# Re-pacing of the expert-choice work interleaved with the hidden-layer units: `pace`, and the step counts of `choose_tensor` and `choose_scalar`

A Trainium2 kernel in raw Bass, reviewed for correctness before it was run.

## The reference

~~~python
import jax, jax.numpy as jnp
from jax import lax
import numpy as np
D_MODEL = 1024
BATCH = 1
SEQ = 512
DEPTH = 1
MIX_WIDTH = D_MODEL
RET_HEADS = 4
RET_DK = MIX_WIDTH // (2 * RET_HEADS)
RET_DV = MIX_WIDTH // (2 * RET_HEADS)
RET_WIDTH = RET_HEADS * RET_DV
RET_CHUNK = 128
DIFF_HEADS = 4
DIFF_DQK = MIX_WIDTH // (4 * DIFF_HEADS)
DIFF_DV = 2 * DIFF_DQK
DIFF_WIDTH = DIFF_HEADS * DIFF_DV
Q_BLOCK = 128
IN_SPLITS = [RET_HEADS * RET_DK, RET_HEADS * RET_DK, RET_WIDTH, RET_WIDTH,
             DIFF_HEADS * 2 * DIFF_DQK, DIFF_HEADS * 2 * DIFF_DQK, DIFF_WIDTH]
IN_COLS = sum(IN_SPLITS)
IN_OFFSETS = [int(o) for o in np.cumsum(IN_SPLITS)[:-1]]
PEER_HEADS = 8
PEER_TOPK = 16
N_KEYS = 128
N_EXPERTS = N_KEYS * N_KEYS
PEER_DQ = 256
PEER_TOKEN_BLOCK = 128
RMS_EPS = 1e-6
NEG_INF = -1e30
def rmsnorm(x, g=None):
    xf = x.astype(jnp.float32)
    y = xf * lax.rsqrt(jnp.mean(xf * xf, axis=-1, keepdims=True) + RMS_EPS)
    if g is not None:
        y = y * g.astype(jnp.float32)
    return y.astype(x.dtype)
def lambda_init(layer_idx):
    return 0.8 - 0.6 * float(np.exp(-0.3 * layer_idx))
def retention(q, k, v):
    B, T, H, dk = q.shape
    dv = v.shape[-1]
    C = RET_CHUNK
    N = T // C
    log_gamma = jnp.log1p(-jnp.exp2(-5.0 - jnp.arange(H, dtype=jnp.float32)))
    def chunks(a):
        return a.astype(jnp.float32).reshape(B, N, C, H, a.shape[-1]).transpose(1, 0, 3, 2, 4)
    qc, kc, vc = chunks(q), chunks(k) * (dk ** -0.5), chunks(v)
    idx = jnp.arange(C, dtype=jnp.float32)
    rel = idx[:, None] - idx[None, :]
    intra = jnp.where(rel >= 0, jnp.exp(log_gamma[:, None, None] * jnp.maximum(rel, 0.0)), 0.0)
    cross = jnp.exp(log_gamma[:, None] * (idx + 1.0))
    kdec = jnp.exp(log_gamma[:, None] * (C - 1.0 - idx))
    cdec = jnp.exp(log_gamma * C)
    def step(S, inp):
        qi, ki, vi = inp
        o = jnp.einsum('bhij,bhjv->bhiv', jnp.einsum('bhid,bhjd->bhij', qi, ki) * intra[None], vi)
        o = o + jnp.einsum('bhid,bhdv->bhiv', qi, S) * cross[None, :, :, None]
        S = S * cdec[None, :, None, None] + jnp.einsum('bhjd,bhjv->bhdv', ki * kdec[None, :, :, None], vi)
        return S, o
    S0 = jnp.zeros((B, H, dk, dv), jnp.float32)
    _, o = lax.scan(step, S0, (qc, kc, vc))
    return o.transpose(1, 0, 3, 2, 4).reshape(B, T, H, dv)
def alibi_slopes(n_heads):
    return jnp.exp2(-8.0 * (jnp.arange(n_heads, dtype=jnp.float32) + 1.0) / n_heads)
def diff_attention(q, k, v, lam):
    B, T, H, _, d = q.shape
    dv = v.shape[-1]
    C = Q_BLOCK
    N = T // C
    qb = (q.astype(jnp.float32) * (d ** -0.5)).reshape(B, N, C, H, 2, d).transpose(1, 0, 3, 4, 2, 5)
    kt = k.astype(jnp.float32).transpose(0, 2, 3, 1, 4)
    vt = v.astype(jnp.float32).transpose(0, 2, 1, 3)
    slopes = alibi_slopes(H)
    kpos = jnp.arange(T)
    def block(args):
        qi, start = args
        qpos = start + jnp.arange(C)
        dist = (qpos[:, None] - kpos[None, :]).astype(jnp.float32)
        bias = jnp.where(dist >= 0, -slopes[:, None, None] * dist, NEG_INF)
        s = jnp.einsum('bhpid,bhpjd->bhpij', qi, kt) + bias[None, :, None]
        p = jax.nn.softmax(s, axis=-1)
        a = p[:, :, 0] - lam * p[:, :, 1]
        return jnp.einsum('bhij,bhjv->bhiv', a, vt)
    o = lax.map(block, (qb, jnp.arange(N) * C))
    return o.transpose(1, 0, 3, 2, 4).reshape(B, T, H, dv)
def peer(xn, wq, subkeys, u, v):
    B, T, D = xn.shape
    xt = xn.reshape(-1, PEER_TOKEN_BLOCK, D)
    K = PEER_TOPK
    def block(xb):
        t = xb.shape[0]
        q = (xb @ wq).reshape(t, PEER_HEADS, 2, PEER_DQ // 2)
        s = jnp.einsum('thpd,hpkd->thpk', q, subkeys).astype(jnp.float32)
        s_top, i_top = lax.top_k(s, K)
        cand = (s_top[:, :, 0, :, None] + s_top[:, :, 1, None, :]).reshape(t, PEER_HEADS, K * K)
        c_top, c_idx = lax.top_k(cand, K)
        i1 = jnp.take_along_axis(i_top[:, :, 0], c_idx // K, axis=-1)
        i2 = jnp.take_along_axis(i_top[:, :, 1], c_idx % K, axis=-1)
        e = i1 * N_KEYS + i2
        g = jax.nn.softmax(c_top, axis=-1)
        ue = jnp.take(u, e, axis=0)
        ve = jnp.take(v, e, axis=0)
        act = jax.nn.gelu(jnp.einsum('thkd,td->thk', ue, xb).astype(jnp.float32), approximate=False)
        return jnp.einsum('thk,thkd->td', (g * act).astype(xb.dtype), ve)
    return lax.map(block, xt).reshape(B, T, D)
def first_inputs(seed: int = 0) -> dict:
    key = jax.random.key(seed)
    ks = jax.random.split(key, 13)
    f = jnp.float32
    x = jax.random.normal(ks[0], (BATCH, SEQ, D_MODEL), f)
    norm_mix_g = 1.0 + 0.02 * jax.random.normal(ks[1], (DEPTH, D_MODEL), f)
    w_in = jax.random.normal(ks[2], (DEPTH, D_MODEL, IN_COLS), f) * D_MODEL ** -0.5
    diff_lambda = 0.1 * jax.random.normal(ks[3], (DEPTH, 4, DIFF_DQK), f)
    diff_subln_g = 1.0 + 0.02 * jax.random.normal(ks[4], (DEPTH, DIFF_DV), f)
    w_out = jax.random.normal(ks[5], (DEPTH, MIX_WIDTH, D_MODEL), f) * MIX_WIDTH ** -0.5
    norm_ffn_g = 1.0 + 0.02 * jax.random.normal(ks[6], (DEPTH, D_MODEL), f)
    peer_wq = jax.random.normal(ks[7], (DEPTH, D_MODEL, PEER_HEADS * PEER_DQ), f) * D_MODEL ** -0.5
    peer_subkeys = jax.random.normal(ks[8], (DEPTH, PEER_HEADS, 2, N_KEYS, PEER_DQ // 2), f) * (PEER_DQ // 2) ** -0.5
    peer_u = jax.random.normal(ks[9], (DEPTH, N_EXPERTS, D_MODEL), f) * D_MODEL ** -0.5
    peer_v = jax.random.normal(ks[10], (DEPTH, N_EXPERTS, D_MODEL), f) * PEER_TOPK ** -0.5
    final_norm_g = 1.0 + 0.02 * jax.random.normal(ks[11], (D_MODEL,), f)
    return {"x": x, "norm_mix_g": norm_mix_g, "w_in": w_in, "diff_lambda": diff_lambda,
            "diff_subln_g": diff_subln_g, "w_out": w_out, "norm_ffn_g": norm_ffn_g,
            "peer_wq": peer_wq, "peer_subkeys": peer_subkeys, "peer_u": peer_u,
            "peer_v": peer_v, "final_norm_g": final_norm_g}
def first_block(x, norm_mix_g, w_in, diff_lambda, diff_subln_g, w_out, norm_ffn_g,
              peer_wq, peer_subkeys, peer_u, peer_v, final_norm_g):
    B, T, D = x.shape
    for l in range(DEPTH):
        h = rmsnorm(x, norm_mix_g[l])
        proj = h @ w_in[l]
        rq, rk, rv, rg, dq, dk, dv = jnp.split(proj, IN_OFFSETS, axis=-1)
        ry = retention(rq.reshape(B, T, RET_HEADS, RET_DK), rk.reshape(B, T, RET_HEADS, RET_DK),
                       rv.reshape(B, T, RET_HEADS, RET_DV))
        ry = rmsnorm(ry).reshape(B, T, RET_WIDTH)
        ret_out = (jax.nn.silu(rg.astype(jnp.float32)) * ry).astype(x.dtype)
        li = lambda_init(l)
        lp = diff_lambda[l].astype(jnp.float32)
        lam = jnp.exp(jnp.sum(lp[0] * lp[1])) - jnp.exp(jnp.sum(lp[2] * lp[3])) + li
        dy = diff_attention(dq.reshape(B, T, DIFF_HEADS, 2, DIFF_DQK), dk.reshape(B, T, DIFF_HEADS, 2, DIFF_DQK),
                            dv.reshape(B, T, DIFF_HEADS, DIFF_DV), lam)
        diff_out = (rmsnorm(dy, diff_subln_g[l]) * (1.0 - li)).reshape(B, T, DIFF_WIDTH).astype(x.dtype)
        x = x + jnp.concatenate([ret_out, diff_out], axis=-1) @ w_out[l]
        x = x + peer(rmsnorm(x, norm_ffn_g[l]), peer_wq[l], peer_subkeys[l], peer_u[l], peer_v[l])
    return rmsnorm(x, final_norm_g)
CHUNK = 64
EPS = 1e-6
N_HEADS_A = 8
N_KV_A = 2
HEAD_DIM = 64
ROT_DIM = HEAD_DIM // 4
ROPE_THETA = 500000.0
N_IDX_HEADS = 8
IDX_DIM = 32
IDX_ROT_DIM = IDX_DIM // 4
TOPK_MAX = 256
WIDTH_A = N_HEADS_A * HEAD_DIM
POOL_WINDOWS = (2, 4, 8, 16)
N_POOL_GROUPS = 4
POOL_GROUP_DIM = 128
WIDTH_B = N_POOL_GROUPS * POOL_GROUP_DIM
N_BRANCHES = 2
SPLIT_SIZES = (
    WIDTH_A,
    N_KV_A * HEAD_DIM,
    N_KV_A * HEAD_DIM,
    N_IDX_HEADS * IDX_DIM,
    IDX_DIM,
    N_IDX_HEADS,
    WIDTH_A,
    WIDTH_B,
    WIDTH_B,
    N_BRANCHES * D_MODEL,
)
D_IN = int(sum(SPLIT_SIZES))
SPLIT_POINTS = [int(s) for s in np.cumsum(SPLIT_SIZES)[:-1]]
def rms_norm(t, g):
    tf = t.astype(jnp.float32)
    tf = tf * lax.rsqrt(jnp.mean(tf * tf, axis=-1, keepdims=True) + EPS)
    return (tf * g.astype(jnp.float32)).astype(t.dtype)
def rope_tables(positions, rot_dim):
    half = rot_dim // 2
    inv_freq = ROPE_THETA ** (-jnp.arange(half, dtype=jnp.float32) / half)
    ang = positions.astype(jnp.float32)[..., None] * inv_freq
    return jnp.cos(ang), jnp.sin(ang)
def apply_partial_rope(t, cos, sin):
    half = cos.shape[-1]
    tf = t.astype(jnp.float32)
    c = cos[:, :, None, :]
    s = sin[:, :, None, :]
    t1 = tf[..., :half]
    t2 = tf[..., half:2 * half]
    out = jnp.concatenate([t1 * c - t2 * s, t1 * s + t2 * c, tf[..., 2 * half:]], axis=-1)
    return out.astype(t.dtype)
def dsa_attention(q, k, v, qi, ki, wi, k_sel):
    B, S = q.shape[0], q.shape[1]
    n_blocks = S // Q_BLOCK
    rep = N_HEADS_A // N_KV_A
    key_chunk = jnp.arange(S) // CHUNK
    scale = HEAD_DIM ** -0.5
    def block(i):
        start = i * Q_BLOCK
        qb = lax.dynamic_slice_in_dim(q, start, Q_BLOCK, axis=1)
        qib = lax.dynamic_slice_in_dim(qi, start, Q_BLOCK, axis=1)
        wib = lax.dynamic_slice_in_dim(wi, start, Q_BLOCK, axis=1)
        q_chunk = (start + jnp.arange(Q_BLOCK)) // CHUNK
        allowed = key_chunk[None, :] <= q_chunk[:, None]
        logits = jnp.einsum('bqhd,bsd->bqhs', qib, ki)
        iscore = jnp.einsum('bqhs,bqh->bqs', jax.nn.relu(logits), wib).astype(jnp.float32)
        iscore = jnp.where(allowed[None], iscore, -jnp.inf)
        _, idx = lax.top_k(iscore, k_sel)
        valid = key_chunk[idx] <= q_chunk[None, :, None]
        kg = jax.vmap(lambda kb, ib: kb[ib])(k, idx)
        vg = jax.vmap(lambda vb, ib: vb[ib])(v, idx)
        qg = qb.reshape(B, Q_BLOCK, N_KV_A, rep, HEAD_DIM)
        s = jnp.einsum('bqgrd,bqkgd->bqgrk', qg, kg).astype(jnp.float32) * scale
        s = jnp.where(valid[:, :, None, None, :], s, -jnp.inf)
        p = jax.nn.softmax(s, axis=-1).astype(v.dtype)
        o = jnp.einsum('bqgrk,bqkgd->bqgrd', p, vg)
        return o.reshape(B, Q_BLOCK, N_HEADS_A * HEAD_DIM)
    out = lax.map(block, jnp.arange(n_blocks))
    return out.transpose(1, 0, 2, 3).reshape(B, S, N_HEADS_A * HEAD_DIM)
def multiscale_pool(u, pool_w, pool_scale):
    B, S = u.shape[0], u.shape[1]
    ug = u.astype(jnp.float32).reshape(B, S, N_POOL_GROUPS, POOL_GROUP_DIM)
    cs = jnp.cumsum(ug, axis=1)
    t = jnp.arange(S)
    outs = []
    for g, w in enumerate(POOL_WINDOWS):
        c = cs[:, :, g]
        lagged = jnp.pad(c, ((0, 0), (w, 0), (0, 0)))[:, :S]
        count = jnp.minimum(t + 1, w).astype(jnp.float32)[None, :, None]
        outs.append((c - lagged) / count - ug[:, :, g])
    pooled = jnp.stack(outs, axis=2).astype(u.dtype)
    mixed = jnp.einsum('bsgc,gcd->bsgd', pooled, pool_w)
    return mixed.reshape(B, S, WIDTH_B) * pool_scale
def second_inputs(seed: int = 0) -> dict:
    key = jax.random.key(seed)
    ks = jax.random.split(key, 13)
    f32 = jnp.float32
    x = jax.random.normal(ks[0], (BATCH, SEQ, D_MODEL), f32)
    offsets = jax.random.randint(ks[1], (BATCH, 1), 0, 100000, dtype=jnp.int32)
    positions = (jnp.arange(SEQ, dtype=jnp.int32)[None, :] + offsets).astype(jnp.int32)
    norm_g = 1.0 + 0.02 * jax.random.normal(ks[2], (DEPTH, D_MODEL), f32)
    w_in = jax.random.normal(ks[3], (DEPTH, D_MODEL, D_IN), f32) * D_MODEL ** -0.5
    merge_bias = 0.02 * jax.random.normal(ks[4], (DEPTH, N_BRANCHES, D_MODEL), f32)
    q_norm_g = 1.0 + 0.02 * jax.random.normal(ks[5], (DEPTH, HEAD_DIM), f32)
    k_norm_g = 1.0 + 0.02 * jax.random.normal(ks[6], (DEPTH, HEAD_DIM), f32)
    pool_w = jax.random.normal(ks[7], (DEPTH, N_POOL_GROUPS, POOL_GROUP_DIM, POOL_GROUP_DIM), f32) * POOL_GROUP_DIM ** -0.5
    pool_scale = 1.0 + 0.1 * jax.random.normal(ks[8], (DEPTH, WIDTH_B), f32)
    w_branch_a = jax.random.normal(ks[9], (DEPTH, WIDTH_A, D_MODEL), f32) * WIDTH_A ** -0.5
    w_branch_b = jax.random.normal(ks[10], (DEPTH, WIDTH_B, D_MODEL), f32) * WIDTH_B ** -0.5
    w_out = jax.random.normal(ks[11], (DEPTH, D_MODEL, D_MODEL), f32) * D_MODEL ** -0.5
    return {"x": x, "positions": positions, "norm_g": norm_g, "w_in": w_in,
            "merge_bias": merge_bias, "q_norm_g": q_norm_g, "k_norm_g": k_norm_g,
            "pool_w": pool_w, "pool_scale": pool_scale, "w_branch_a": w_branch_a,
            "w_branch_b": w_branch_b, "w_out": w_out}
def second_block(x, positions, norm_g, w_in, merge_bias, q_norm_g, k_norm_g, pool_w, pool_scale,
              w_branch_a, w_branch_b, w_out):
    B, S = x.shape[0], x.shape[1]
    k_sel = min(TOPK_MAX, S // 4)
    cos_a, sin_a = rope_tables(positions, ROT_DIM)
    cos_i, sin_i = rope_tables(positions, IDX_ROT_DIM)
    for layer in range(DEPTH):
        h = rms_norm(x, norm_g[layer])
        proj = h @ w_in[layer]
        q, k, v, qi, ki, wi, z_a, u_b, z_b, gates = jnp.split(proj, SPLIT_POINTS, axis=-1)
        q = q.reshape(B, S, N_HEADS_A, HEAD_DIM)
        k = k.reshape(B, S, N_KV_A, HEAD_DIM)
        v = v.reshape(B, S, N_KV_A, HEAD_DIM)
        q = apply_partial_rope(rms_norm(q, q_norm_g[layer]), cos_a, sin_a)
        k = apply_partial_rope(rms_norm(k, k_norm_g[layer]), cos_a, sin_a)
        qi = apply_partial_rope(qi.reshape(B, S, N_IDX_HEADS, IDX_DIM), cos_i, sin_i) * (IDX_DIM ** -0.5)
        ki = apply_partial_rope(ki[:, :, None, :], cos_i, sin_i)[:, :, 0, :]
        wi = wi * (N_IDX_HEADS ** -0.5)
        a = dsa_attention(q, k, v, qi, ki, wi, k_sel) * jax.nn.silu(z_a)
        b = multiscale_pool(u_b, pool_w[layer], pool_scale[layer]) * jax.nn.silu(z_b)
        g = jax.nn.sigmoid(gates.reshape(B, S, N_BRANCHES, D_MODEL) + merge_bias[layer])
        y = g[:, :, 0] * (a @ w_branch_a[layer]) + g[:, :, 1] * (b @ w_branch_b[layer])
        x = x + y @ w_out[layer]
    return x
def setup_inputs(seed=0):
    out = dict(first_inputs(seed))
    for name, value in second_inputs(seed + 1).items():
        if name != "x":
            out[name + "_2"] = value
    return out
def reference(
    x, norm_mix_g, w_in, diff_lambda, diff_subln_g, w_out, norm_ffn_g, peer_wq, peer_subkeys,
    peer_u, peer_v, final_norm_g, positions_2, norm_g_2, w_in_2, merge_bias_2, q_norm_g_2,
    k_norm_g_2, pool_w_2, pool_scale_2, w_branch_a_2, w_branch_b_2, w_out_2,
):
    x = first_block(
        x, norm_mix_g, w_in, diff_lambda, diff_subln_g, w_out, norm_ffn_g, peer_wq,
        peer_subkeys, peer_u, peer_v, final_norm_g,
    )
    return second_block(
        x, positions_2, norm_g_2, w_in_2, merge_bias_2, q_norm_g_2, k_norm_g_2, pool_w_2,
        pool_scale_2, w_branch_a_2, w_branch_b_2, w_out_2,
    )
_drawn_inputs = setup_inputs
def setup_inputs(seed=0):
    import zlib
    import numpy as np
    out = dict(_drawn_inputs(seed))
    spreads = {}
    factors = {'diff_lambda': 6.481,
     'diff_subln_g': 3.642,
     'norm_ffn_g': 3.312,
     'norm_g_2': 5.734,
     'merge_bias_2': 8.0,
     'q_norm_g_2': 8.0,
     'k_norm_g_2': 8.0}
    for name, (base, spread) in spreads.items():
        noise = np.random.default_rng([zlib.crc32(name.encode()), seed]).standard_normal(out[name].shape)
        drawn = base * np.exp(spread * noise) if base else spread * noise
        out[name] = __import__('jax').numpy.asarray(drawn.astype(out[name].dtype))
    for name, factor in factors.items():
        out[name] = (out[name] * factor).astype(out[name].dtype)
    return out
~~~

## The kernel before

This version passed the check below.

Parts that the change does not touch are left out, as marked.

~~~python
from concourse import mybir
import concourse.bass as bass
import numpy as np
F32 = mybir.dt.float32
F32R = mybir.dt.float32r
F16 = mybir.dt.float16
I32 = mybir.dt.int32
U32 = mybir.dt.uint32
ALU = mybir.AluOpType
ACT = mybir.ActivationFunctionType
AX_X = mybir.AxisListType.X
P = 128
T = 512
D = 1024
TT = T // P
KT = D // P
BANK = 512
RMS_EPS = 1e-6
NEG = -1e30
RET_HEADS, RET_D = 4, 128
DIFF_HEADS, DIFF_DQK, DIFF_DV = 4, 64, 128
LAMBDA_INIT = 0.8 - 0.6 * float(np.exp(-0.3 * 0))
PEER_HEADS, PEER_TOPK, N_KEYS = 8, 16, 128
HK = PEER_HEADS * PEER_TOPK
HP = PEER_HEADS * 2
A_HEADS, KV_HEADS, HEAD_DIM = 8, 2, 64
IDX_HEADS, IDX_DIM = 8, 32
K_SEL = min(256, T // 4)
ROPE_THETA = 500000.0
POOL_WINDOWS = (2, 4, 8, 16)
class Lane:
# ... lines 32 to 45 left out
    def settle(self, n=None):
        self.wait_ge(self.own, self.steps if n is None else n)
class Region:
    def __init__(self, nc, start):
# ... lines 50 to 55 left out
def semaphores(nc, names):
    return [nc.alloc_semaphore(name) for name in names.split()]
# ... lines 58 to 122 left out
class WeightStream:
    ROWS, RAW, PAIRS = 2, 3, 3
    BYTES = ROWS * BANK * 4 * (RAW + 2 * PAIRS)
# ... lines 126 to 133 left out
    def add(self, name, weights, columns, token_major, n_banks=4, first_row=0):
# ... lines 135 to 138 left out
        for k in range(0, tiles, rows):
            k = (k + first_row) % tiles
            before = self.multiplied_after[-1] if self.chunks else 0
            self.chunks.append((view[:, k:k + rows, :], rows, width))
            self.multiplied_after.append(before + n_banks)
# ... lines 144 to 149 left out
class Machine:
    def __init__(self, nc, dram):
# ... lines 152 to 158 left out
        self.bank = [nc.alloc_psum_tensor(f"bank{i}", [P, BANK], F32) for i in range(8)]
# ... lines 160 to 234 left out
def project_tensor(m, name, data, data_ready, banks, freed, between=None):
# ... lines 236 to 238 left out
    for c in range(g.chunk, g.end):
        weight_high, weight_low = st.part(st.high[c % st.PAIRS], c), st.part(st.low[c % st.PAIRS], c)
        pe.wait_ge(s.weights_low, c + 1)
        for i, b in enumerate(banks):
            if c == g.chunk:
                m.await_bank(b)
            for r in range(g.rows):
                k = (c - g.chunk) * g.rows + r
                if i == 0:
                    pe.wait_ge(*data_ready(k))
                part = slice(i * P, i * P + P if g.token_major else min(i * P + P, g.width))
                if g.token_major:
                    left = (high[:, k, part], low[:, k, part])
                    right = (weight_high[:, r, 0:g.width], weight_low[:, r, 0:g.width])
                    out = m.bank[b][:, 0:g.width]
                else:
                    left = (weight_high[:, r, part], weight_low[:, r, part])
                    right = (high[:, k, :], low[:, k, :])
# ... lines 257 to 286 left out
NORM_X, NORM_DIFF, NORM_RET, NORM_FFN, NORM_LAST, NORM_KV, NORM_Q = (1, 2), 3, 4, (5, 6), (7, 8, 9, 10), 11, 12
# ... lines 288 to 323 left out
DIFF_ITEMS = [(h, t) for h in range(DIFF_HEADS) for t in range(TT)]
EVICTED_ACT = {"diff_q": 0, "diff_k": 4, "diff_v": 8, "ret_q": 10, "ret_k": 12, "ret_v": 14, "ret_gate": 16}
EVICTED_DVE = {"diff_k": 0, "diff_v": 4, "ret_q": 6, "ret_k": 8, "ret_v": 10}
# ... lines 327 to 464 left out
def mixing_scalar(m, keep, b):
# ... lines 466 to 514 left out
    def head_squares(first, h):
        sums = keep.head_scale[:, 4 * first:4 * first + 16]
        for t in range(TT):
# ... lines 518 to 520 left out
            act.engine.activation(b.junk[:, :], head, ACT.Square, accum_out=sums[:, 4 * t + h:4 * t + h + 1]).then_inc(
                s.ret_squared if first else s.diff_squared, 1)
            squared[first] += 1
    def attention():
# ... lines 525 to 558 left out
    for name in ("ret_q", "ret_k", "ret_v"):
        project_scalar(m, name, lambda: next(attending, None))
        for i in (1, 3):
            out = b.token[name] if name == "ret_v" else b.feature[name]
            evict(name, i, out[:, i, :], m.bank[i][:, :])
    def retention():
# ... lines 565 to 602 left out
def mixing_vector(m, keep, b):
# ... lines 604 to 639 left out
    project_vector(m, "diff_v")
    for i in (0, 2):
        evict("diff_v", i, b.token["diff_v"][:, i, :], m.bank[i][:, :])
    dve.wait_ge(s.lambda_arrived, 16)
    for n in range(2):
        v.tensor_tensor_reduce(out=b.lambda_rows[:, 2 * n, :], in0=b.lambda_rows[:, 2 * n, :], in1=b.lambda_rows[:, 2 * n + 1, :],
                               scale=1.0, scalar=0.0, op0=ALU.mult, op1=ALU.add,
                               accum_out=b.lambda_sums[:, n:n + 1]).then_inc(s.lambda_summed, 1)
    dve.wait_ge(s.lambda_powered, 1)
    dve.step(v.tensor_tensor(b.lam, b.lambda_sums[:, 2:3], b.lambda_sums[:, 3:4], ALU.subtract))
    dve.settle()
    dve.step(v.tensor_scalar(b.lam, b.lam, LAMBDA_INIT, None, ALU.add))
    dve.wait_ge(s.subln_arrived, 16)
    lam_ready = dve.step(v.tensor_scalar(b.subln[:, :], b.subln[:, :], 1.0 - LAMBDA_INIT, None, ALU.mult))
    heads_out = []
    def score(i):
        h, t = DIFF_ITEMS[i]
        n = (t + 1) * P
        scores, (top, total, share) = b.scores[i % 3], b.weigh_columns(i)
        for half in range(2):
            dve.wait_ge(s.diff_scored, 2 * i + half + 1)
            if i >= 3:
                dve.wait_ge(s.diff_turned, i - 2)
            dve.wait_ge(s.alibi_arrived, 16)
            v.scalar_tensor_tensor(out=scores[:, half, 0:n], in0=keep.alibi[:, T - P - t * P:T],
                                   scalar=2.0 ** (-8.0 * (h + 1) / DIFF_HEADS), in1=m.bank[4 + half][:, 0:n],
                                   op0=ALU.mult, op1=ALU.add).then_inc(s.diff_biased, 1)
        dve.wait_ge(s.diff_biased, 2 * i + 2)
        dve.step(v.tensor_reduce(top, scores[:, :, 0:n], AX_X, ALU.max))
        dve.settle()
        v.tensor_scalar(top, top, -1.0, None, ALU.mult).then_inc(s.diff_negated, 1)
    def subtract(i):
        h, t = DIFF_ITEMS[i]
        n = (t + 1) * P
        scores, (top, total, share) = b.scores[i % 3], b.weigh_columns(i)
        dve.wait_ge(s.diff_powered, 2 * i + 2)
        dve.step(v.reciprocal(share, total))
        dve.settle()
        dve.step(v.tensor_scalar(share[:, 1:2], share[:, 1:2], b.lam, None, ALU.mult))
        dve.settle()
        dve.step(v.tensor_scalar(scores[:, 1, 0:n], scores[:, 1, 0:n], share[:, 1:2], None, ALU.mult))
        dve.settle()
        v.scalar_tensor_tensor(out=scores[:, 0, 0:n], in0=scores[:, 0, 0:n], scalar=share[:, 0:1], in1=scores[:, 1, 0:n],
                               op0=ALU.mult, op1=ALU.subtract).then_inc(s.diff_softmaxed, 1)
    def scale_heads(first, nth, factor):
        sums, scratch, scale = (keep.head_scale[:, 32 * n + 4 * first:32 * n + 4 * first + 16] for n in range(3))
        dve.wait_ge(s.ret_squared if first else s.diff_squared, 16)
        dve.step(rms_vector(m, nth, sums, scratch, scale, P))
        dve.settle()
        for t in range(TT):
            for h in range(4):
                head = b.mix[:, t, (first + h) * P:(first + h) * P + P]
                v.scalar_tensor_tensor(out=head, in0=head, scalar=scale[:, 4 * t + h:4 * t + h + 1], in1=factor(h, t),
                                       op0=ALU.mult, op1=ALU.mult).then_inc(s.head_scaled, 1)
            yield
    def attention():
        for i in range(len(DIFF_ITEMS) + 3):
            if i < len(DIFF_ITEMS):
                score(i)
                yield
            if 0 <= i - 3 < len(DIFF_ITEMS) and DIFF_ITEMS[i - 3][1] == TT - 1:
                heads_out.append(i)
            if 0 <= i - 2 < len(DIFF_ITEMS):
                yield
            if 0 <= i - 1 < len(DIFF_ITEMS):
                subtract(i - 1)
                yield
        for _ in range(DIFF_HEADS):
            yield
        yield from scale_heads(0, NORM_DIFF, lambda h, t: b.subln[:, :])
    dve.settle(max(lam_ready, zeroed))
    attending = attention()
    for name in ("ret_q", "ret_k", "ret_v"):
        project_vector(m, name, lambda: next(attending, None))
        for i in (0, 2):
            out = b.token[name] if name == "ret_v" else b.feature[name]
            evict(name, i, out[:, i, :], m.bank[i][:, :])
    def retention():
        dve.wait_ge(s.diff_turned, len(DIFF_ITEMS))
        for h in range(RET_HEADS):
            for j in range(TT):
                n = (TT - j) * P
                dve.wait_ge(s.ret_scored, 4 * h + j + 1)
                if h:
                    dve.wait_ge(s.ret_multiplied, h)
                dve.wait_ge(s.decay_arrived, 16)
                v.tensor_tensor(b.ret_weights[:, j, 0:n], m.bank[4 + j % 2][:, 0:n], keep.decay[:, h * T:h * T + n],
                                ALU.mult).then_inc(s.ret_weighted, 1)
                yield
            yield
    background = attention_then_retention(attending, retention(), heads_out)
    project_vector(m, "ret_gate", lambda: (next(background, None), next(background, None)))
    for _ in background:
        pass
    def split_mix(k, bank):
        dve.wait_ge(s.turned_high, KT + k + 1)
        v.tensor_tensor(b.mix_low[:, k, :], m.bank[bank][:, :], b.mix_high[:, k, :].bitcast(F32), ALU.subtract).then_inc(s.turned_low, 1)
    for k in range(4):
        split_mix(k, 4 + k)
    def retention_rows():
        dve.wait_ge(*evicted(m, "ret_gate", 3))
        yield from scale_heads(4, NORM_RET, lambda h, t: b.token["ret_gate"][:, t, h * P:h * P + P])
        for k in range(4, 8):
            split_mix(k, k)
            yield
    background = retention_rows()
    for g in range(2):
        project_vector(m, f"w_out{g}", lambda: next(background, None))
        for t in range(TT):
            dve.wait_ge(s.multiplied, m.stream.summed(f"w_out{g}", t))
            part = x[:, t, half_of(g)]
            v.tensor_tensor(part, part, m.bank[4 * g + t][:, :], ALU.add).then_inc(s.x_added, 1)
EARLY_BANKS = (0, 1, 2, 3)
GATE_BANKS = (4, 5, 6, 7)
DENSE = TT - 1
TD = DENSE * P
GATE_CHUNK = 64
CHUNKS = TD // GATE_CHUNK
HOT = 16
TWO = 2
BLOCKS = TD // HOT
COMBINE_BANKS = (4, 5, 6, 7, 0, 1)
HALF_TILES = [(half, t) for half in range(2) for t in range(TT)]
ROWS, UNITS = 8, 16
FIRST_ROW = 10
GATE_SCALE = 2.0 ** 15
BATCH = 4
GROUP = 4
PAIR = 2
GROUPS = N_KEYS // GROUP
STEPS = N_KEYS // PAIR
U_RAW, U_PAIRS, OUTS = 4, 3, 3
CHOICE_STEPS = HP // 2 + PEER_HEADS // 2
EARLY = (N_KEYS - 12, N_KEYS - 9, N_KEYS - 7, N_KEYS - 5, N_KEYS - 3, N_KEYS - 2)
def pace(j):
    return 1 + (j % 4 == 3) if j < 64 else 2
def tile_of(i):
    return (i + 1) % TT
def rows_by(n):
    steps = STEPS - 4 - FIRST_ROW
    return min(HK, max(0, (n + 1 - FIRST_ROW) * HK // steps))
class Peer:
    def __init__(self, m, keep):
        nc = m.nc
        region = Region(nc, keep.rows_at)
        self.xn_high = region.tensor("xn_high", [P, KT, T], F32R)
        self.xn_low = region.tensor("xn_low", [P, KT, T], F32R)
        self.chosen = [region.tensor(n, [P, TD], dtype) for n, dtype in (("key1", F16), ("key2", F16), ("gate", F32))]
        region.at = keep.rows_at + 36864
        self.scores_at = region.at
        self.scores = region.tensor("scores", [P, TT, HP, N_KEYS], F32)
        after_scores = region.at
        self.u_raw_at = keep.stream_at - U_RAW * KT * P * 4
        self.subkeys = region.tensor("subkeys", [P, HP, N_KEYS], F32)
        self.query = region.tensor("query", [P, HP, T], F32)
        self.normed = region.tensor("normed_ffn", [P, TT, D], F32)
        assert region.at <= self.u_raw_at
        region = Region(nc, after_scores)
        self.work = [region.tensor(f"top_work{i}", [P, 2 * N_KEYS], F32) for i in range(2)]
        self.cand = [region.tensor(f"candidates{i}", [P, PEER_TOPK, PEER_TOPK], F32) for i in range(2)]
        self.top = region.tensor("top", [P, HP, PEER_TOPK], F32)
        self.places = region.tensor("places", [P, HP, PEER_TOPK], U32)
        self.keys = region.tensor("top_keys", [P, PEER_HEADS, 2, PEER_TOPK], F16)
        self.best = region.tensor("best", [P, PEER_HEADS, PEER_TOPK], F32)
        self.best_at = region.tensor("best_at", [P, PEER_HEADS, PEER_TOPK], U32)
        self.digit = region.tensor("digit", [P, 2, PEER_HEADS, PEER_TOPK], U32)
        self.digit_value = region.tensor("digit_value", [P, 2, PEER_HEADS, PEER_TOPK], F16)
        self.ranks = region.tensor("ranks", [P, PEER_TOPK], F16)
        self.match = region.tensor("match", [P, 2, HK, PEER_TOPK], F16)
        self.picked = region.tensor("picked", [P, 3, HK], F32)
        self.total = region.tensor("gate_total", [P, 2, PEER_HEADS], F32)
        region = Region(nc, self.scores_at)
        self.stages = [region.tensor(f"gate_stage{i}", [P, N_KEYS, GATE_CHUNK], F32) for i in range(2)]
        self.every_key = region.tensor("every_key", [P, N_KEYS, TWO], F16)
        self.parts = [region.tensor(f"gate_part{i}", [P, TD], F16) for i in range(2)]
        rows = [P, HOT // TWO, N_KEYS, TWO]
        self.hot1 = [region.tensor(f"hot1_{i}", rows, F16) for i in range(2)]
        self.hot2 = region.tensor("hot2", rows, F16)
        self.weighed = [[region.tensor(f"hot2_part{p}_{i}", rows, F16) for p in range(2)] for i in range(2)]
        at_raw, at_pairs = Region(nc, self.u_raw_at), Region(nc, keep.stream_at)
        self.u_raw = [at_raw.tensor(f"u_raw{i}", [P, KT, P], F32) for i in range(U_RAW)]
        self.u_high = [at_pairs.tensor(f"u_high{i}", [P, KT, P], F32R) for i in range(U_PAIRS)]
        self.u_low = [at_pairs.tensor(f"u_low{i}", [P, KT, P], F32R) for i in range(U_PAIRS)]
        self.hidden = [at_pairs.tensor(f"hidden{i}", [P, T], F32) for i in range(OUTS)]
        assert at_pairs.at <= keep.stream_at + WeightStream.BYTES
        hot_end = region.at
        region = Region(nc, self.scores_at)
        self.gate_in = [region.tensor(f"gate_in{i}", [P, CHUNKS, GROUP, GATE_CHUNK], F32) for i in range(2)]
        self.hidden_in = [region.tensor(f"hidden_in{i}", [P, GROUP, TD], F32) for i in range(2)]
        self.v_raw = [region.tensor(f"v_raw{i}", [P, PAIR, D], F32) for i in range(2)]
        self.row = [region.tensor(f"row{i}", [P, D], F32) for i in range(2)]
        self.values_at = region.at
        self.v_pair = [[region.tensor(f"v_{n}{i}", [P, PAIR, D], F32R) for n in ("high", "low")] for i in range(2)]
        early = [region.tensor(f"w_{n}0", [P, GROUP, TD], F32R) for n in ("high", "low")]
        self.row.append(region.tensor("row2", [P, D], F32))
        region.at = max(region.at, hot_end)
        self.unit_places = region.tensor("unit_places", [P, HK], U32)
        self.row_places = region.tensor("row_places", [P, HK], U32)
        self.row_gate = region.tensor("row_gate", [P, HK], F32)
        self.unit = region.tensor("row_unit", [P, HK], F32)
        self.row_weight = region.tensor("row_weight", [P, HK], F32)
        self.place_value = region.tensor("place_value", [P, HK], F32)
        self.place_square = region.tensor("place_square", [P, P], F32)
        self.token = region.tensor("token_number", [P, 1], F32)
        assert region.at <= self.u_raw_at
        after_xn = Region(nc, keep.rows_at)
        late = [after_xn.tensor(f"w_{n}1", [P, GROUP, TD], F32R) for n in ("high", "low")]
        self.row.append(after_xn.tensor("row3", [P, D], F32))
        assert after_xn.at <= keep.rows_at + 16384
        self.w_pair = [early, late]
        over_raw = Region(nc, self.u_raw_at)
        self.row += [over_raw.tensor(f"row{i}", [P, D], F32) for i in range(4, ROWS)]
    def rows(self, i):
        return self.cand[i % 2][:, :, :].rearrange("p a b -> p (a b)"), self.work[i % 2][:, :], self.best[:, i, :], self.best_at[:, i, :]
def query_ready(m, i):
    return (m.s.query_act if i % 2 else m.s.query_dve), i // 2 + 1
def scores_ready(m, t, g):
    return (m.s.scores_act if g % 2 else m.s.scores_dve), 2 * t + g // 2 + 1
def scores_sync(m, keep, p):
    sp, s = m.sp, m.s
    sp.wait_ge(s.multiplied, m.stream.summed("w_out1", 3))
    sp.wait_ge(s.x_added, 8)
    sp.wait_ge(s.norm_squared_act, 12)
    sp.engine.dma_start(p.subkeys[:, :, :], m.dram["subkeys"]).then_inc(s.subkeys_arrived, 16)
    for n in range(40, m.open):
        load_weights(m, n)
def scores_tensor(m, keep, p, hidden):
    pe, s = m.pe, m.s
    for k in range(KT):
        m.await_bank(k)
        for t in range(TT):
            pe.wait_ge(s.rows_scaled_act, TT + t + 1)
            pe.wait_ge(s.rows_scaled_dve, TT + t + 1)
            step = pe.engine.transpose(m.bank[k][:, t * P:t * P + P], p.normed[:, t, k * P:k * P + P], keep.ident[:, :])
        step.then_inc(s.turned, 1)
        m.bank_freed[k] = (s.turned_low, 2 * KT + k + 1)
    for g in range(4):
        project_tensor(m, f"wq{g}", (p.xn_high, p.xn_low), lambda k: (s.turned_low, 2 * KT + k + 1),
                       [(g % 2) * 4 + i for i in range(4)], lambda i: query_ready(m, 4 * g + i))
    next(hidden)
    pe.wait_ge(s.subkeys_arrived, 16)
    for t in range(TT):
        for g in range(4):
            b = (4 * t + g) % 8
            m.await_bank(b)
            pe.wait_ge(*query_ready(m, 4 * g + 2))
            pe.wait_ge(*query_ready(m, 4 * g + 3))
            for i in range(4):
                step = pe.engine.matmul(m.bank[b][:, i * P:i * P + P], p.query[:, 4 * g + i, t * P:t * P + P],
                                        p.subkeys[:, 4 * g + i, :], start=True, stop=True)
            step.then_inc(s.keys_scored, 1)
            m.bank_freed[b] = scores_ready(m, t, g)
def scores_scalar(m, keep, p, hidden):
    act, s = m.act, m.s
    halves, total, scratch, scale = small_columns(keep.norm_small)
    act.wait_ge(s.x_added, 8)
    for pair in (0, 2):
        rms_scalar(m, NORM_FFN[pair // 2], scratch[:, pair:pair + 2])
        act.wait_ge(s.norm_scale, 2 + pair // 2 + 1)
        for t in (pair, pair + 1):
            act.engine.activation(p.normed[:, t, half_of(0)], keep.x[:, t, half_of(0)], ACT.Copy,
                                  scale=scale[:, t:t + 1]).then_inc(s.rows_scaled_act, 1)
    for k in range(KT):
        act.wait_ge(s.turned, 2 * KT + k + 1)
        act.engine.activation(p.xn_high[:, k, :], m.bank[k][:, :], ACT.Copy, scale=keep.gains[1][:, k:k + 1]).then_inc(s.turned_high, 1)
    for g in range(4):
        project_scalar(m, f"wq{g}")
        for i in (1, 3):
            act.wait_ge(s.multiplied, m.stream.summed(f"wq{g}", i))
            act.engine.activation(p.query[:, 4 * g + i, :], m.bank[(g % 2) * 4 + i][:, :], ACT.Copy).then_inc(s.query_act, 1)
    next(hidden)
    for t in range(TT):
        for g in (1, 3):
            act.wait_ge(s.keys_scored, 4 * t + g + 1)
            act.engine.activation(p.scores[:, t, 4 * g:4 * g + 4, :], m.bank[(4 * t + g) % 8][:, :].rearrange("p (a k) -> p a k", a=4),
                                  ACT.Copy).then_inc(s.scores_act, 1)
def scores_vector(m, keep, p, hidden):
    dve, s = m.dve, m.s
    v = dve.engine
    halves, total, scratch, scale = small_columns(keep.norm_small)
    for pair in (0, 2):
        two = slice(pair, pair + 2)
        dve.wait_ge(s.norm_squared_act, 8 + pair + 2)
        sums = halves[:, 2 * pair:2 * pair + 4].rearrange("p (t h) -> p t h", h=2)
        dve.step(v.tensor_tensor(total[:, two], sums[:, :, 0], sums[:, :, 1], ALU.add))
        dve.settle()
        rms_vector(m, NORM_FFN[pair // 2], total[:, two], scratch[:, two], scale[:, two], D).then_inc(s.norm_scale, 1)
        dve.wait_ge(s.norm_scale, 2 + pair // 2 + 1)
        for t in (pair, pair + 1):
            v.tensor_scalar(p.normed[:, t, half_of(1)], keep.x[:, t, half_of(1)], scale[:, t:t + 1], None,
                            ALU.mult).then_inc(s.rows_scaled_dve, 1)
    for k in range(KT):
        dve.wait_ge(s.turned_high, 2 * KT + k + 1)
        v.scalar_tensor_tensor(out=p.xn_low[:, k, :], in0=m.bank[k][:, :], scalar=keep.gains[1][:, k:k + 1],
                               in1=p.xn_high[:, k, :].bitcast(F32), op0=ALU.mult, op1=ALU.subtract).then_inc(s.turned_low, 1)
    for g in range(4):
        project_vector(m, f"wq{g}")
        for i in (0, 2):
            dve.wait_ge(s.multiplied, m.stream.summed(f"wq{g}", i))
            v.tensor_copy(p.query[:, 4 * g + i, :], m.bank[(g % 2) * 4 + i][:, :]).then_inc(s.query_dve, 1)
    next(hidden)
    for t in range(TT):
        for g in (0, 2):
            dve.wait_ge(s.keys_scored, 4 * t + g + 1)
            v.tensor_copy(p.scores[:, t, 4 * g:4 * g + 4, :],
                          m.bank[(4 * t + g) % 8][:, :].rearrange("p (a k) -> p a k", a=4)).then_inc(s.scores_dve, 1)
def choose_tensor(m, keep, p):
    pe, s = m.pe, m.s
    yield
    for t in range(TT):
        for _ in range(CHOICE_STEPS + 6):
            yield
        if t < DENSE:
            b = GATE_BANKS[t % 4]
            pe.wait_ge(s.picked, t + 1)
            m.await_bank(b)
            for i in range(3):
                step = pe.engine.transpose(m.bank[b][:, i * P:i * P + P], p.picked[:, i, :], keep.ident[:, :])
            step.then_inc(s.picked_turned, 1)
            m.bank_freed[b] = (s.picked_moved, 3 * t + 3)
        yield
def choose_scalar(m, keep, p):
    act, s = m.act, m.s
    yield
    for t in range(TT):
        for _ in range(CHOICE_STEPS):
            yield
        act.wait_ge(s.gate_shifted, t + 1)
        act.engine.activation(p.picked[:, 2, :], p.picked[:, 2, :], ACT.Exp).then_inc(s.gate_powered, 1)
        for _ in range(6):
            yield
        if t < DENSE:
            b = GATE_BANKS[t % 4]
            act.wait_ge(s.picked_turned, t + 1)
            for i in range(3):
                act.engine.activation(p.chosen[i][:, t * P:t * P + P], m.bank[b][:, i * P:i * P + P], ACT.Copy).then_inc(s.picked_moved, 1)
        yield
def top_sixteen(dve, pairs):
    v = dve.engine
    first = [dve.step(v.max(top[:, 0:8], values)) for values, work, top, places in pairs]
    for n, (values, work, top, places) in enumerate(pairs):
        dve.settle(first[n])
        dve.step(v.max_index(places[:, 0:8], top[:, 0:8], values))
    rest = [dve.step(v.match_replace(work, top[:, 0:8], values, -3e38)) for values, work, top, places in pairs]
    for n, (values, work, top, places) in enumerate(pairs):
        dve.settle(rest[n])
        first[n] = dve.step(v.max(top[:, 8:16], work))
    for n, (values, work, top, places) in enumerate(pairs):
        dve.settle(first[n])
        dve.step(v.max_index(places[:, 8:16], top[:, 8:16], work))
def choose_vector(m, keep, p):
    dve, s = m.dve, m.s
    v = dve.engine
    dve.wait_ge(*scores_ready(m, TT - 1, 2))
    dve.wait_ge(*scores_ready(m, TT - 1, 3))
    yield
    for t in range(TT):
        tile = tile_of(t)
        for hp in range(0, HP, 2):
            top_sixteen(dve, [(p.scores[:, tile, hp + i, :], p.work[i][:, 0:N_KEYS], p.top[:, hp + i, :], p.places[:, hp + i, :])
                              for i in range(2)])
            yield
        dve.settle()
        dve.step(v.tensor_copy(p.keys[:, :, :, :].rearrange("p h a r -> p (h a) r"), p.places[:, :, :]))
        for h in range(0, PEER_HEADS, 2):
            for i in range(2):
                a = p.top[:, 2 * (h + i), :].unsqueeze(2).broadcast_to([P, PEER_TOPK, PEER_TOPK])
                c = p.top[:, 2 * (h + i) + 1, :].unsqueeze(1).broadcast_to([P, PEER_TOPK, PEER_TOPK])
                dve.step(v.tensor_tensor(p.cand[i][:, :, :], a, c, ALU.add))
            dve.settle()
            top_sixteen(dve, [p.rows(h), p.rows(h + 1)])
            yield
        gate = p.picked[:, 2, :].rearrange("p (h k) -> p h k", h=PEER_HEADS)
        wide = [P, PEER_HEADS, PEER_TOPK]
        dve.settle()
        dve.wait_ge(s.picked_turned, t)
        v.tensor_tensor(gate, p.best[:, :, :], p.best[:, :, 0:1].broadcast_to(wide), ALU.subtract).then_inc(s.gate_shifted, 1)
        dve.step(v.tensor_scalar(p.digit[:, 0, :, :], p.best_at[:, :, :], 4, None, ALU.logical_shift_right))
        dve.step(v.tensor_scalar(p.digit[:, 1, :, :], p.best_at[:, :, :], 15, None, ALU.bitwise_and))
        dve.settle()
        dve.step(v.tensor_copy(p.digit_value[:, :, :, :], p.digit[:, :, :, :]))
        dve.wait_ge(s.gate_powered, t + 1)
        dve.step(v.tensor_reduce(p.total[:, 0, :], gate, AX_X, ALU.add))
        dve.settle()
        dve.step(v.reciprocal(p.total[:, 1, :], p.total[:, 0, :]))
        dve.settle()
        dve.step(v.tensor_tensor(gate, gate, p.total[:, 1, :].unsqueeze(2).broadcast_to(wide), ALU.mult))
        yield
        wide = [P, 2 * HK, PEER_TOPK]
        match = p.match[:, :, :, :].rearrange("p a k r -> p (a k) r")
        if t == 0:
            dve.step(v.tensor_copy(p.ranks[:, :], keep.counting[:, 0:PEER_TOPK]))
            dve.settle()
        chosen_rank = p.digit_value[:, :, :, :].rearrange("p a h k -> p (a h k)").unsqueeze(2).broadcast_to(wide)
        dve.step(v.tensor_tensor(match, chosen_rank, p.ranks[:, :].unsqueeze(1).broadcast_to(wide), ALU.is_equal))
        dve.settle()
        yield
        for half in range(2):
            part = p.match[:, half, :, :].rearrange("p (h k) r -> p h k r", h=PEER_HEADS)
            of_rank = p.keys[:, :, half, :].unsqueeze(2).broadcast_to([P, PEER_HEADS, PEER_TOPK, PEER_TOPK])
            dve.step(v.tensor_tensor(part, part, of_rank, ALU.mult))
        dve.settle()
        yield
        n = PEER_TOPK // 2
        while n > 1:
            dve.step(v.tensor_tensor(match[:, :, 0:n], match[:, :, 0:n], match[:, :, n:2 * n], ALU.add))
            dve.settle()
            n //= 2
        yield
        both = p.picked[:, 0:2, :].rearrange("p a k -> p (a k)")
        v.tensor_tensor(both, match[:, :, 0], match[:, :, 1], ALU.add).then_inc(s.picked, 1)
        yield
        yield
        if t == DENSE:
            place_rows(m, keep, p)
        yield
def place_rows(m, keep, p):
    dve, s = m.dve, m.s
    v = dve.engine
    key1, key2, gate = (p.picked[:, i, :] for i in range(3))
    dve.wait_ge(s.picked, TT)
    dve.step(v.tensor_tensor(p.place_square[:, :], keep.ident[:, :], keep.counting[:, :], ALU.mult))
    dve.settle()
    dve.step(v.tensor_reduce(p.token[:, :], p.place_square[:, :], AX_X, ALU.add))
    dve.step(v.tensor_copy(p.row_gate[:, :], gate))
    dve.settle()
    dve.step(v.tensor_scalar(p.unit[:, :], key1, float(T), p.token[:, :], ALU.mult, ALU.add))
    dve.settle()
    dve.step(v.scalar_tensor_tensor(out=p.place_value[:, :], in0=key2, scalar=float(P * T), in1=p.unit[:, :], op0=ALU.mult, op1=ALU.add))
    dve.settle()
    v.tensor_copy(p.unit_places[:, :], p.place_value[:, :]).then_inc(s.places_ready, 1)
    dve.step(v.scalar_tensor_tensor(out=p.row_weight[:, :], in0=key1, scalar=float(N_KEYS), in1=key2, op0=ALU.mult, op1=ALU.add))
    dve.settle()
    v.tensor_copy(p.row_places[:, :], p.row_weight[:, :]).then_inc(s.places_ready, 1)
    dve.wait_ge(s.places_ready, 2)
def gates_tensor(m, keep, p):
    pe, s = m.pe, m.s
    for _ in range((1 + 4 + 3) * BATCH):
        yield
    for n in range(BLOCKS):
        for q in range(HOT // BATCH):
            b = GATE_BANKS[q % 4]
            pe.wait_ge(s.hot_parts, 2 * n + 2)
            m.await_bank(b)
            for i in range(BATCH):
                for part in range(2):
                    t, of_two = divmod(q * BATCH + i, TWO)
                    step = pe.engine.matmul(m.bank[b][:, i * P:i * P + P], p.hot1[n % 2][:, t, :, of_two],
                                            p.weighed[n % 2][part][:, t, :, of_two], start=(part == 0), stop=(part == 1))
                if i == BATCH - 1:
                    step.then_inc(s.gates_built, 1)
                    m.bank_freed[b] = (s.gates_moved, 4 * n + q + 1)
                yield
def gates_scalar(m, keep, p):
    act, s = m.act, m.s
    act.wait_ge(s.picked_turned, DENSE)
    act.wait_ge(s.places_ready, 2)
    for _ in range(1 + 4 + 3):
        yield
    for n in range(BLOCKS):
        for q in range(HOT // BATCH):
            at = n * HOT + q * BATCH
            chunk, within = at // GATE_CHUNK, at % GATE_CHUNK
            act.wait_ge(s.gates_built, 4 * n + q + 1)
            if chunk >= 2:
# ... lines 1105 to 1112 left out
def gates_vector(m, keep, p):
# ... lines 1114 to 1144 left out
    for n in range(BLOCKS):
        following = make_hot(n + 1) if n + 1 < BLOCKS else iter(())
        for q in range(HOT // BATCH):
            next(following, None)
# ... lines 1149 to 1425 left out
def outputs_added(m, half, t):
    return (m.s.v_added, DENSE * half + t) if t else (m.s.rows_added, HK)
TWO_PI = 2.0 * float(np.pi)
TURN = (6.28125, float(np.float32(1.9350051879882812e-03)), 0.0)
TURN = (TURN[0], TURN[1], TWO_PI - TURN[0] - TURN[1])
ROUND = 1.5 * 2.0 ** 23
PI_BELOW = 3.1415925
FREQS = 12
SPARE = 1.2
MADE = {"kvi": 0, "u_b": 4, "z_b": 8, "z_a": 12, "q": 16}
MOVED = (2, 4, 5, 6, 10, 11, 12, 13, 14)
TURN_KEYS, TURN_INDEX_Q, TURN_INDEX_K, TURN_Q = 0, 2, 4, 5
A_ITEMS = [(t, h) for t in range(TT) for h in range(A_HEADS)]
COLUMNS = IDX_DIM + IDX_HEADS
ROUNDS = K_SEL // 8
# ... lines 1441 to 1586 left out
def two_tensor(m, keep, w, combining):
# ... lines 1588 to 1709 left out
    for half in range(2):
        for branch in range(2):
            if half == 0:
                freed = lambda i: (s.gate_moved, 4 * branch + i + 1)
            else:
                freed = lambda i: (s.gate_opened, 8 + 4 * branch + i + 1)
            project_tensor(m, f"gate{half}{branch}", h, h_ready, range(4), freed, between(spare, mixes, attending, choosing, attending))
# ... lines 1717 to 1737 left out
def two_scalar(m, keep, w, combining):
# ... lines 1739 to 1894 left out
    for half in range(2):
        for branch in range(2):
            name = f"gate{half}{branch}"
            project_scalar(m, name, between(spare, mixes, attending, choosing, attending))
            for i in range(4):
                act.wait_ge(s.multiplied, m.stream.summed(name, i))
                if half == 0:
                    act.engine.activation(w.gate[branch][:, i, :], m.bank[i][:, :], ACT.Copy).then_inc(s.gate_moved, 1)
                else:
                    act.wait_ge(s.y_low, 4)
                    open_gate(branch, i, half, m.bank[i][:, :])
# ... lines 1906 to 1933 left out
def two_vector(m, keep, w, combining):
# ... lines 1935 to 2061 left out
    def scoring():
        for t in range(1, TT):
            n = (t + 1) * P
            total = w.bias[:, t, 0:n]
            for head in range(IDX_HEADS):
# ... lines 2067 to 2071 left out
                v.scalar_tensor_tensor(out=total, in0=w.relus[head % 2][:, 0:n], scalar=w.weight[:, t, head:head + 1],
                                       in1=total if head else w.allowed[:, T - n:T], op0=ALU.mult, op1=ALU.add).then_inc(s.index_added, 1)
                yield index_cost(t)
    chosen = [0]
# ... lines 2076 to 2277 left out
OUTPUT = "out"
def program(nc, dram):
    dram["gates"] = nc.dram_tensor("gates_scratch", [T // GATE_CHUNK, P, N_KEYS, GATE_CHUNK], F32).ap()
    dram["hidden"] = nc.dram_tensor("hidden_scratch", [N_KEYS, P, T], F32).ap()
# ... lines 2282 to 2294 left out
def kernel(**inputs):
# ... lines 2296 to 2330 left out
    for name, array in laid.items():
        array = _np.ascontiguousarray(array)
        arrays[f"in_{name}"] = array
        dram[name] = nc.dram_tensor(f"in_{name}", array.shape, _mybir.dt.from_np(array.dtype), kind="ExternalInput").ap()
    dram[OUTPUT] = nc.dram_tensor("result", (T, D), F32, kind="ExternalOutput").ap()
# ... lines 2336 to 2339 left out
~~~

## The change

The top-k choice runs as background steps between the 128 hidden units on each engine, and the gate building follows it. The new `pace` gives three background steps per two units up to unit 52, then two per unit, so that the choice ends sooner and the gate matrices start about a dozen units earlier. The transposes of the picked keys on the tensor engine and their evacuation on the scalar engine move one step closer to the vector step that produces them.

~~~diff
--- before.py
+++ after.py
@@ -771,9 +771,9 @@
 U_RAW, U_PAIRS, OUTS = 4, 3, 3
 CHOICE_STEPS = HP // 2 + PEER_HEADS // 2
 EARLY = (N_KEYS - 12, N_KEYS - 9, N_KEYS - 7, N_KEYS - 5, N_KEYS - 3, N_KEYS - 2)
 def pace(j):
-    return 1 + (j % 4 == 3) if j < 64 else 2
+    return 1 + j % 2 if j < 52 else 2
 def tile_of(i):
     return (i + 1) % TT
 def rows_by(n):
     steps = STEPS - 4 - FIRST_ROW
@@ -946,9 +946,9 @@
 def choose_tensor(m, keep, p):
     pe, s = m.pe, m.s
     yield
     for t in range(TT):
-        for _ in range(CHOICE_STEPS + 6):
+        for _ in range(CHOICE_STEPS + 5):
             yield
         if t < DENSE:
             b = GATE_BANKS[t % 4]
             pe.wait_ge(s.picked, t + 1)
@@ -965,9 +965,9 @@
         for _ in range(CHOICE_STEPS):
             yield
         act.wait_ge(s.gate_shifted, t + 1)
         act.engine.activation(p.picked[:, 2, :], p.picked[:, 2, :], ACT.Exp).then_inc(s.gate_powered, 1)
-        for _ in range(6):
+        for _ in range(5):
             yield
         if t < DENSE:
             b = GATE_BANKS[t % 4]
             act.wait_ge(s.picked_turned, t + 1)
~~~

## The check

The check is the build for the chip, then a run in the instruction-level simulator with its race detector on. The run must end, and the outputs must be finite and agree with the reference within bounds. The ways it can end:

A. it passes
B. a data race: two accesses to the same memory (SBUF, PSUM or DRAM) that nothing orders, a PSUM bank conflict among them
C. a semaphore race: a wait that different increments can meet, or an increment or clear that is not ordered with a wait and can change what the wait sees
D. deadlock or hang: instructions wait on each other for ever, whether the build finds the cycle, the simulator stops, or the run times out
E. NaN or inf turns up in an output or on the way
F. wrong values: finite, but they differ from the reference by more than the check allows
G. a read of memory that was never written or still holds another tile's data, or an access out of bounds
H. the build refuses the kernel: no space, an operand or instruction that the hardware rules do not allow, or a check of the builder such as low-precision accumulation
I. the chip stops the program with an error

## The review, before the run

The loop that calls `pace(j)` is left out. It is assumed that each engine advances its own generator `pace(j)` times at unit j, and that choice and gates are chained.

**Data ordering.** No wait or increment changes.
- `p.picked`: the vector engine overwrites it only after `dve.wait_ge(s.picked_turned, t)`. The tensor engine reads it after `pe.wait_ge(s.picked, t + 1)`. The in-place Exp sits between `gate_shifted` and `gate_powered`. Safe.
- `p.chosen`: the scalar engine writes it after `picked_turned`. The bank is released at `(s.picked_moved, 3 * t + 3)`, and three copies per tile match that. Safe.
- Banks: the choice uses only `GATE_BANKS`, and `bank_freed` is set and read in tensor program order. Safe.
- The stages reuse the scores' memory behind `act.wait_ge(s.places_ready, 2)`. Safe.
- Totals: `gate_shifted`, `gate_powered` and `picked` reach 4, and `picked_turned` reaches 3. These agree with the waits.
- Shapes, dtypes, memory layout and arithmetic are untouched.

**Emission order, the real risk.** Steps per tile, after one initial yield:
- Vector: 8 + 4 for the top-k, then gate, match, multiply, fold, picked, a blank and the place step. That is 19, unchanged.
- Tensor before: 18 + 1 = 19. After: 17 + 1 = 18.
- Scalar before: 12 + 6 + 1 = 19. After: 12 + 5 + 1 = 18.

The three engines used to advance in lockstep. Now the tensor and scalar engines gain one step on the vector engine with every tile.

Under the new pace, units 2i and 2i+1 carry steps 3i+1 and 3i+2, 3i+3:

| Wait | Waiter's step (unit) | Vector producer's step (unit) |
|---|---|---|
| `gate_shifted`, t=0 | 14 (9) | 14 (9) |
| `gate_shifted`, t=1 | 32 (21) | 33 (21) |
| `gate_shifted`, t=2 | 50 (33) | 52 (34) |
| `picked`, t=2, tensor | 55 (36) | 56 (37) |
| `gate_shifted`, t=3 | 68 (45) | 71 (47) |
| `places_ready`, gates start, scalar | 74 (49) | 77 (51) |

In the old version every waiter stood at or after its producer's step. Now the scalar engine can stand at unit 45 waiting for work that the vector engine emits at unit 47, with the vector engine's own hidden work for the intervening units in front of it.

That hidden work most likely needs the scalar engine. The kernel splits elsewhere with a scalar high part followed by a vector subtract, as in `turned_high` and `turned_low`. The buffers `u_high` and `u_low` with `U_PAIRS = 3` suggest the same here. The vector engine's low part for a later unit would then wait for a high part that lies behind the scalar engine's blocked `act.wait_ge(s.gate_shifted, t + 1)`.

If both engines split the same unit ahead at unit j, a lead of one unit already closes the cycle at t=2. If the scalar engine runs one unit ahead and splits before its background step, a lead of one survives. The lead of two at t=3 needs further slack. Engine queues are in order, so neither engine can step around its wait.

The blank yields in `choose_vector` make sense only if the vector stream also carries hidden work, which supports this reading. That cycle would not close if the high parts ran at least two units ahead of the low parts, or if another engine made the low parts.

**Gate phase.** The tensor engine's first `hot_parts` wait moves to step 82. If `gates_vector` spends 1 + 4 steps on setup and the first block, that block is ready at about the same step. The four-step margin is gone. Tensor and scalar remain aligned with each other.

**End of choice.** 52 units give 78 steps. The vector engine needs 77 yields and one final resume, so the new pace fits the 19-step count and not 18.

Least trust: the scalar engine's `gate_shifted` wait for the last tile, and next the `places_ready` wait that opens `gates_scalar`.

Chances: A 0.33, B 0.02, C 0.01, D 0.60, E 0.005, F 0.01, G 0.01, H 0.01, I 0.005.

Forecast: D

## The result

The version deadlocked.

~~~text
DeadlockException: Deadlock detected!
simulate(): machine quiescent with 7 timeline(s) still parked — deadlock:
  core 0 I-12464: parked on SemWait { wait: SyncWait { sync_type: semaphore, id: 156, ant_name: Some("gate_shifted"), wait_mode: sem_ge_imm, wait_value: Some(3), wait_reg: None }, receive_overhead_ns: 8 }
  core 0 I-12466: parked on DeviceAcquire { device: Engine { engine: Activation, component: WAIT_STAGE }, role: OTHER, parts: DeviceParts { mask: 65535, mode: 0 } }
  core 0 I-15416: parked on SemWait { wait: SyncWait { sync_type: semaphore, id: 170, ant_name: Some("u_high"), wait_mode: sem_ge_imm, wait_value: Some(37), wait_reg: None }, receive_overhead_ns: 7 }
  core 0 I-15418: parked on DeviceAcquire { device: Engine { engine: DVE, component: WAIT_STAGE }, role: OTHER, parts: DeviceParts { mask: 65535, mode: 0 } }
  core 0 I-17751: parked on SemWait { wait: SyncWait { sync_type: semaphore, id: 190, ant_name: Some("places_ready"), wait_mode: sem_ge_imm, wait_value: Some(2), wait_reg: None }, receive_overhead_ns: 8 }
  core 0 I-4211: parked on SemWait { wait: SyncWait { sync_type: semaphore, id: 171, ant_name: Some("u_low"), wait_mode: sem_ge_imm, wait_value: Some(37), wait_reg: None }, receive_overhead_ns: 12 }
  core 0 I-476: parked on SemWait { wait: SyncWait { sync_type: semaphore, id: 173, ant_name: Some("hidden_out"), wait_mode: sem_ge_imm, wait_value: Some(34), wait_reg: None }, receive_overhead_ns: 0 }
  Core 0: DVE waits for ACT, ACT waits for DVE.
  Core 0: DVE is stuck at I-15416 (TensorTensor, kernel.py:1221): u_high (Sem170) is 36 and must be >= 37. ACT I-12469 (Activation, kernel.py:1197) would add 1, but comes 4 instructions after I-12464, where ACT is stuck; 91 more instructions would add to it.
  Core 0: ACT is stuck at I-12464 (Activation, kernel.py:968): gate_shifted (Sem156) is 2 and must be >= 3. DVE I-15419 (TensorTensor, kernel.py:1016) would add 1, but comes 2 instructions after I-15416, where DVE is stuck; 1 more instruction would add to it.
  Core 0: PL is stuck at I-17751 (EventSemaphore, just before kernel.py:1286): places_ready (Sem190) is 0 and must be >= 2. DVE I-15717 (TensorCopy, kernel.py:1070) would add 1, but comes 186 instructions after I-15416, where DVE is stuck; 1 more instruction would add to it.
  Core 0: PE is stuck at I-4211 (EventSemaphore, just before kernel.py:1178): u_low (Sem171) is 36 and must be >= 37. DVE I-15416 (TensorTensor, kernel.py:1221) would add 1, but DVE is stuck at it; 91 more instructions would add to it.
[cut]
~~~

## The repair

A later version passed the same check. Against the failing version:

~~~diff
--- before.py
+++ after.py
@@ -1042,19 +1042,18 @@
         yield
         n = PEER_TOPK // 2
         while n > 1:
             dve.step(v.tensor_tensor(match[:, :, 0:n], match[:, :, 0:n], match[:, :, n:2 * n], ALU.add))
             dve.settle()
             n //= 2
         yield
         both = p.picked[:, 0:2, :].rearrange("p a k -> p (a k)")
         v.tensor_tensor(both, match[:, :, 0], match[:, :, 1], ALU.add).then_inc(s.picked, 1)
-        yield
         yield
         if t == DENSE:
             place_rows(m, keep, p)
         yield
 def place_rows(m, keep, p):
     dve, s = m.dve, m.s
     v = dve.engine
     key1, key2, gate = (p.picked[:, i, :] for i in range(3))
     dve.wait_ge(s.picked, TT)
~~~

## Why

**The fault.** The three engines no longer take the same number of background steps per tile in the choice phase. `for _ in range(5):` in `choose_scalar` and `for _ in range(CHOICE_STEPS + 5):` in `choose_tensor` bring those generators to 18 yields per tile. `choose_vector` was not touched and still yields 19 times: 8 + 4 in the top-k loops, then 7 more. The scalar and tensor engines therefore gain one step on the vector engine with every tile.

**The arithmetic.** Each generator spends its first call on the opening `yield`. The scalar engine emits `act.wait_ge(s.gate_shifted, t + 1)` at call 14 + 18t: 14, 32, 50, 68. The vector engine emits the increment of `gate_shifted` at call 14 + 19t: 14, 33, 52, 71. The failing wait is for value 3, so t = 2: the waiter stands at call 50, the producer at call 52. If unit j makes `pace(j)` calls from unit 0 on, call 50 falls in unit 33 and call 52 in unit 34. For t = 1, calls 32 and 33 both fall in unit 21, which agrees with `gate_shifted` having reached 2.

**The cycle, in code order.**
- On ACT, I-12464 (the Exp, `kernel.py:968`) needs `gate_shifted` 3. Behind it stands I-12469, which would raise `u_high` to 37.
- On DVE, I-15416 (`kernel.py:1221`) needs `u_high` 37. Behind it stands I-15419 (`kernel.py:1016`), which would raise `gate_shifted` to 3.

So ACT waits for a DVE instruction behind DVE's stuck one, and DVE waits for an ACT instruction behind ACT's stuck one. The 91 further increments of `u_high` bring its total to 128, which fits one per unit. The vector engine's hidden work for a later unit thus lies between the scalar engine's early wait and its producer.

The other stops that the tool explains hang on this pair. PE needs `u_low` 37 from I-15416 itself. PL needs `places_ready`, which DVE adds 186 instructions later. For I-476, on `hidden_out`, the explaining line is not in the printed output.

**The repair.** It deletes one blank `yield` between the `picked` increment and the `place_rows` test. `choose_vector` then also yields 18 times per tile, and its `gate_shifted` increments come at calls 14, 32, 50 and 68, the scalar engine's own calls. The vector engine's `picked` falls at call 18 + 18t, one call before the tensor engine's wait at 19 + 18t. The `places_ready` increments fall at call 73, one before the scalar engine enters the gate phase at call 74.

The deleted step held no instruction, and no wait was removed or weakened. This cures the order of emission; it does not silence the check.

**Lines that are not the cause.** `return 1 + j % 2 if j < 52 else 2` stays in the version that passed. Under the old pace the same mismatch would put call 32 in unit 25 and call 33 in unit 26, a lead already at t = 1 (not run). The tensor engine's step count is not in the printed cycle, but left at 17 + 1 against 19 it would put the `picked` wait for t = 2 at call 55, before its producer at call 56; the run stopped before showing that.

**Not settled.** The loop over units is left out, so how far ahead each engine splits is inferred. Setting 5 back to 6 in both generators, with the new pace, should also restore the lockstep (not run).

## On a chip

It would hang on a chip as well: each engine waits on a semaphore that only an instruction behind the other's wait can raise. The Trainium skill's "PSUM — Partial Sum Buffer" says that the ScalarE and VectorE queues are strict FIFO, and its "Debugging Trainium Hangs" lists unsatisfiable semaphore waits as a cause of hangs. No chip run is shown.

## The review in hindsight

The review was right, and the deciding step was the count of yields per tile: 19 on the vector engine against 18 on the tensor and scalar engines. From this it drew the table of waiter and producer steps. It then inferred from `U_PAIRS = 3` and the `turned_high` / `turned_low` pattern that the vector engine's low part waits for the scalar engine's high part. The tool's cycle through `u_high` and `gate_shifted` is that one.

One flaw is real but small. The review gave the least trust to "the scalar engine's `gate_shifted` wait for the last tile", while the run stopped at t = 2, one tile earlier. The review had itself written that "a lead of one unit already closes the cycle at t=2" if both engines split the same unit ahead. The lines that would have chosen between the two cases are left out, so this is no fault of reading.

The remark that the new pace "fits the 19-step count and not 18" led nowhere: the repaired version keeps that pace with 18 steps and passes.

## What to carry to other kernels

When work on several in-order engines is interleaved by generators that are advanced in step, the number of yields per trip is part of the synchronization. After any change to a yield count, list for each wait the call at which the waiter and the producer are emitted, over every trip, because a difference of one per trip grows. A waiter emitted ahead of its producer deadlocks as soon as foreground work in front of the producer needs something that the waiting engine issues only behind that wait. Even a blank `yield` counts: the repair here consisted of removing one.
